# A change to a kernel

A Trainium2 kernel in raw Bass. Each change is traced through the code before it is run; then its result is given, and at the end why.

## The inputs

From the reference program:

~~~python
D_MODEL = 1024
BATCH = 1
SEQ = 256
DEPTH = 2
GRID_W = 64
Q_BLOCK = 128
EPS = 1e-6
MIN_FORGET = 1e-20
A_HEADS = 6
A_KV_HEADS = 2
A_GROUP = A_HEADS // A_KV_HEADS
A_HEAD_DIM = 64
A_AXIS_DIM = A_HEAD_DIM // 2
ROPE_THETA = 10000.0
A_WIDTH = A_HEADS * A_HEAD_DIM
A_KV_WIDTH = A_KV_HEADS * A_HEAD_DIM
B_HEADS = 4
B_HEAD_DIM = 48
B_V_DIM = 2 * B_HEAD_DIM
B_QK_WIDTH = B_HEADS * 2 * B_HEAD_DIM
B_WIDTH = B_HEADS * B_V_DIM
C_HEADS = 4
C_KEY_DIM = 64
C_VAL_DIM = 64
C_KEY_WIDTH = C_HEADS * C_KEY_DIM
C_VAL_WIDTH = C_HEADS * C_VAL_DIM
C_CHUNK = 16
D_MIX = A_WIDTH + B_WIDTH + C_VAL_WIDTH
IN_SPLITS = (A_WIDTH, A_KV_WIDTH, A_KV_WIDTH,
             B_QK_WIDTH, B_QK_WIDTH, B_WIDTH,
             C_KEY_WIDTH, C_KEY_WIDTH, C_KEY_WIDTH, C_VAL_WIDTH, C_VAL_WIDTH)
IN_COLS = A_WIDTH + 2 * A_KV_WIDTH + 2 * B_QK_WIDTH + B_WIDTH + 3 * C_KEY_WIDTH + 2 * C_VAL_WIDTH
D_FF = 2816
CONV_W = 3
HEAD_DIM = 64
D_MIX_2 = D_MODEL
D_FF_2 = 2752
NEG_INF = -1e30
def setup_inputs(seed=0):
    out = dict(first_inputs(seed))
    for name, value in second_inputs(seed + 1).items():
        if name != "x":
            out[name + "_2"] = value
    return out
def setup_inputs(seed=0):
    import zlib
    import numpy as np
    out = dict(_drawn_inputs(seed))
    spreads = {}
    factors = {'a_q_norm': 8.0,
     'a_k_norm': 8.0,
     'b_q_norm': 4.32,
     'b_k_norm': 4.499,
     'b_sub_norm': 4.035,
     'c_lb_logits': 3.246,
     'c_out_norm': 6.294,
     'conv_b': 3.641,
     'ev_conv_b_2': 4.69,
     'ev_ln_g_2': 3.803,
     'ev_ln_b_2': 22.419,
     'ev_q_norm_g_2': 8.0,
     'ev_k_norm_g_2': 8.0,
     'ev_sinks_2': 200.0,
     'od_q_norm_g_2': 8.0,
     'od_k_norm_g_2': 8.0,
     'od_pool_scale_2': 9.214}
    for name, (base, spread) in spreads.items():
        noise = np.random.default_rng([zlib.crc32(name.encode()), seed]).standard_normal(out[name].shape)
        drawn = base * np.exp(spread * noise) if base else spread * noise
        out[name] = __import__('jax').numpy.asarray(drawn.astype(out[name].dtype))
    for name, factor in factors.items():
        out[name] = (out[name] * factor).astype(out[name].dtype)
    return out
~~~

## The kernel

This version passes the check below. Parts that the changes do not touch are left out, as marked.

~~~python
import math
import numpy as np
P = 128
D = 1024
SEQ = 256
DC = D // P
FC = 22
KD = FC // 2
RING = 4
EPS = 1e-6
LOWEST = -3.0e38
PHASES = [("mix1", 0), ("ffn1", 0), ("mix1", 1), ("ffn1", 1), ("ffn2", 0), ("even", 0),
# ... lines 13 to 19 left out
PRM = {}
def _prm_layout():
    at = 0
    for name, n in [("n1", 2 * 8), ("nf", 2 * 8), ("n2", 6 * 8), ("cw", 2 * 3 * FC), ("cb", 2 * FC), ("aq", 2), ("ak", 2),
                    ("bq", 2), ("bk", 2), ("lb", 4), ("ecw", 31 * 4), ("ecb", 4), ("lng", 4), ("lnb", 4),
                    ("eq", 1), ("ek", 1), ("oq", 1), ("ok", 1), ("ps", 4)]:
        PRM[name] = at
        at += n
    return at
NPRM = _prm_layout()
# ... lines 30 to 34 left out
LEVELS = [1, 2, 4, 8, 16, 32, 64]
def shape_constants():
# ... lines 37 to 43 left out
    row, col = t // 64, t % 64
# ... lines 45 to 47 left out
    pos = np.where(axis[:, None] == 0, row[None, :], col[None, :]).astype(np.float32)
# ... lines 49 to 70 left out
def build_program(nc, xin, wa, wb, prm_d, row_d, const_d, bias_d, mask_d, pw_d, out):
# ... lines 72 to 78 left out
    U0 = [sum(UNITS[k] for k, _ in PHASES[:n]) for n in range(NPH + 1)]
    NU = U0[-1]
    is_mix = [k in IN_UNITS for k, _ in PHASES]
    F0 = [FC * sum(not m for m in is_mix[:n]) for n in range(NPH)]
    G0 = [FC * sum(k == "ffn1" for k, _ in PHASES[:n]) for n in range(NPH)]
    B0 = [FC * sum(k == "ffn2" for k, _ in PHASES[:n]) for n in range(NPH)]
    Y0 = [sum(IN_UNITS.get(k, 0) for k, _ in PHASES[:n]) for n in range(NPH)]
# ... lines 86 to 89 left out
    with ctx:
        def sb(name, shape, dt=f32, c=ctx):
            return c.enter_context(nc.sbuf_tensor(name, shape, dt))
        def sem(name):
            return ctx.enter_context(nc.semaphore(name))
# ... lines 95 to 102 left out
        prm = sb("prm", [P, NPRM])
# ... lines 104 to 126 left out
        with ExitStack() as turn:
            dg = sb("dg", [P, 31, P], f32, turn)
# ... lines 129 to 132 left out
        gb = [ctx.enter_context(nc.psum_tensor(f"gb{n}", [P, 512], f32)) for n in range(4)]
        mb = [ctx.enter_context(nc.psum_tensor(f"mb{n}", [P, 512], f32)) for n in range(4)]
# ... lines 135 to 142 left out
        operand = (y[:, 15 * SEQ:17 * SEQ], y[:, 17 * SEQ:19 * SEQ])
        ident = con[:, C_ID:C_ID + P]
        ones = con[:, C_ONE:C_ONE + P]
        def yc(c, n=1):
            return y[:, c * SEQ:(c + n) * SEQ]
# ... lines 148 to 153 left out
        def col(name, n=0):
            return prm[:, PRM[name] + n:PRM[name] + n + 1]
# ... lines 156 to 175 left out
        s_dch, s_pch = sem("vector_step"), sem("gpsimd_step")
# ... lines 177 to 180 left out
        OWN = {"mix1": ("rotated roped attn_copied mix_psum mix_sbuf gate_sigs gates_ready k_packed level_scores diag_copied level_copied totals q_up k_up stats "
                        "stats_log stats_rsd c_copied").split(),
               "even": "sigmoids diagonals operands taps_multiplied convolved ln_operand ln_sum ln_log ln_rsd ln_out ln_sig".split(), "odd": ["mix_psum", "pooled"]}
# ... lines 184 to 215 left out
        SQ0 = [DC + len(ACT_SQUARES) * sum(is_mix[:n - 1]) if n else 0 for n in range(NPH)]
        def row0(hs, t):
            return sum(len(h.rows) for h in hs[:t])
        NL = len(LEVELS)
        W = {"mix1": [(1, "sqr", 0), (3, "sum", 0), (3, "norm", 0), (3, "sqr", 1), (5, "sum", 1), (5, "norm", 1),
                      (6, "rotate", 0), (6, "rope", 0), (7, "rotate", 1), (7, "rope", 1), (8, "turn", 0),
                      (9, "attn", 0), (10, "attn", 1), (11, "attn", 2), (12, "attn", 3), (13, "attn", 4), (13, "gsig", 0),
                      (14, "attn", 5), (14, "gates", 0), (15, "gates", 1), (16, "level", 0), (17, "turn", 1), (17, "level", 1), (18, "turn", 2),
                      (18, "level", 2), (19, "level", 3), (19, "turn", 3), (20, "level", 4), (20, "turn", 4), (20, "sqr", 2),
                      (21, "level", 5), (21, "sum", 2), (21, "norm", 2), (22, "level", 6), (22, "sqr", 3), (23, "sum", 3),
                      (23, "attn", 6), (23, "level", 7), (23, "norm", 3), (24, "level", 8), (24, "sqr", 4), (25, "sum", 4),
                      (25, "norm", 4), (25, "attn", 7), (25, "sqr", 5), (26, "sum", 5), (26, "cout", 0), (26, "norm", 5)] +
                     [(26, "attn", 8), (26, "kout", 0), (26, "attn", 9), (26, "kout", 1), (26, "attn", 10), (26, "kout", 2), (26, "attn", 11),
                      (26, "kout", 3), (26, "kout", 4), (26, "attn", 12), (26, "ksplit", -1), (26, "kout", 5), (26, "kout", 6), (26, "attn", 13)] +
                     [(26, "kout", q) for q in range(7, 12)] + [(26, "post", 0)],
# ... lines 231 to 240 stand in the diff
                      (14, "ln", 5), (14, "ksplit", 0), (14, "attn", 11), (14, "ksplit", 1)],
             "odd": [(2, "turn", 0), (4, "turn", 1), (5, "sqr", 0), (6, "sum", 0), (6, "norm", 0), (7, "sqr", 1), (8, "sum", 1),
                     (8, "norm", 1), (8, "attn", 0), (9, "sqr", 2), (9, "attn", 1), (10, "sum", 2), (10, "norm", 2),
                     (10, "attn", 2), (11, "sqr", 3), (11, "attn", 3), (12, "sum", 3), (12, "norm", 3), (12, "attn", 4),
                     (13, "attn", 5), (14, "attn", 6), (14, "pool", 0), (15, "attn", 7), (15, "pool", 1), (16, "kout", 0),
                     (16, "kout", 1), (16, "kout", 2), (16, "kout", 3), (16, "attn", 8), (16, "pool", 2), (16, "attn", 9), (16, "kout", 4), (16, "kout", 5), (16, "kout", 6), (16, "kout", 7), (16, "pool", 3), (16, "ksplit", 0),
                     (16, "attn", 10), (16, "kout", 8), (16, "kout", 9), (16, "kout", 10), (16, "kout", 11), (16, "ksplit", 1), (16, "attn", 11), (16, "ksplit", 2)]}
        def outputs(kind, what, t):
            if what == "attn":
                hs = heads(kind)
                return 1 if 4 <= t < len(hs) + 4 and hs[t - 4].chunk is not None and t % 2 == 1 else 0
            if what == "ln":
                return 4 if t == 4 else 0
# ... lines 254 to 262 left out
        def sums_of(o):
            return gb[o % 4][:, o // 4 * SEQ:(o // 4 + 1) * SEQ]
# ... lines 265 to 269 left out
        def taps_of(part):
            return range(8 * part, min(31, 8 * part + 8))
# ... lines 272 to 279 left out
        def placed(kind, what):
            return sum(w == what and g >= 0 for _, w, g in W[kind])
        K0 = [(DC - 1) * sum(is_mix[:n]) for n in range(NPH)]
        X0 = [DC * sum(not m for m in is_mix[:n]) for n in range(NPH)]
        T0 = [16 * sum(is_mix[:n + 1]) for n in range(NPH)]
        block = ctx.enter_context(nc.Block())
        @block.sync
        def _(sp):
            sp.dma_start(raw[:, 0, 0:DC * P], wa[0, :, :]).then_inc(s_raw[0], 16)
            sp.dma_start(prm[:, :], prm_d).then_inc(s_prm, 16)
# ... lines 290 to 299 left out
            def load(i, slot, src, width):
                if not isinstance(i, int) or i >= RING:
                    sp.wait_ge(s_lo, i - (RING - 1))
                sp.dma_start(raw[:, slot, 0:width], src).then_inc(s_raw[slot], 16)
# ... lines 304 to 333 left out
        def _(pool):
            steps = [0]
            def link(ins):
                steps[0] += 1
                ins.then_inc(s_pch, 1)
                pool.wait_ge(s_pch, steps[0])
            nc.gpsimd.memset(gs[:, :, :], 0.0).then_inc(s_eps, 1)
            nc.gpsimd.memset(eps[:, :], EPS).then_inc(s_eps, 1)
            def norm(n):
                for c in range(DC):
                    pool.wait_ge(s_xo, DC * (n - 1) + c + 1)
                    xc = x[:, c * SEQ:(c + 1) * SEQ]
                    if c == 0:
                        link(nc.gpsimd.tensor_tensor(acc[:, :], xc, xc, ALU.mult))
                    else:
# ... lines 349 to 352 left out
                        else:
                            link(nc.gpsimd.tensor_tensor(square, xc, xc, ALU.mult))
                        ins = nc.gpsimd.tensor_tensor(acc[:, :], acc[:, :], square, ALU.add)
                        if c < DC - 1:
                            link(ins)
                        else:
                            ins.then_inc(s_acc, 1)
            def square(m, n, g, group):
# ... lines 361 to 365 left out
                nc.gpsimd.tensor_tensor(sq[:, 0:w], yc(c, len(gains)), yc(c, len(gains)), ALU.mult).then_inc(m["qk_squared"], 1)
            def key_level(m, b):
                w = LEVELS[b]
                src, dst, nblk = tt[b % 2], tt[(b + 1) % 2], SEQ // w
                step = src.shape[-1]
# ... lines 371 to 376 left out
                for hp in range(2):
                    kv = view(kk[:, hp, 0, 0:1], [[2 * w, nblk // 2], [SEQ + w, 2], [1, w]])
                    tot = view(src[:, 3 * hp + 1, 1:2], [[2, nblk // 2], [step - 1, 2], [0, w]])
                    ins = nc.gpsimd.tensor_tensor(kv, kv, tot, ALU.mult)
                ins.then_inc(m["k_up"], 1)
                if b < NL - 1:
# ... lines 383 to 385 left out
                    nc.gpsimd.tensor_tensor(view(dst[:, 0, 0:1], [[dst.shape[-1], 6], [1, nblk // 2]]),
                                            view(src[:, 0, 0:1], [[step, 6], [2, nblk // 2]]),
                                            view(src[:, 0, 1:2], [[step, 6], [2, nblk // 2]]),
                                            ALU.mult).then_inc(m["totals"], 1)
            def pool_chunk(m, c, n):
# ... lines 391 to 395 left out
                link(nc.gpsimd.tensor_copy(qqf[:, 8:8 + SEQ], yc(12 + c)))
                for k in range(c + 1):
                    a, b = bufs[k % 2], bufs[(k + 1) % 2]
                    link(nc.gpsimd.tensor_tensor(b[:, 8:8 + SEQ], a[:, 8:8 + SEQ], a[:, 8 - 2 ** k:8 - 2 ** k + SEQ], ALU.add))
# ... lines 400 to 402 left out
                link(nc.gpsimd.tensor_tensor(p[:, 16:SEQ], sums[:, 24:8 + SEQ], view(inv, [[0, SEQ - 16]]), ALU.mult))
                nc.gpsimd.tensor_tensor(p, p, yc(12 + c), ALU.subtract).then_inc(m["pooled"], 1)
            for n, (kind, l) in enumerate(PHASES):
                if n:
                    norm(n)
                if is_mix[n]:
                    for _, what, g in W[kind]:
                        if what == "sqr":
# ... lines 411 to 415 left out
                else:
                    F, G = F0[n], G0[n]
                    pool.wait_ge(s_rs, n + 1)
                    with pool.Fori(0, FC // 2) as it:
                        for j in range(2):
# ... lines 421 to 425 left out
                            part = ds(it * (2 * SEQ) + j * SEQ, SEQ)
                            pool.wait_ge(s_guh, it * 2 + (F + j + 1))
                            nc.gpsimd.tensor_tensor(gul[:, part], gu[:, j, :], guh[:, part].bitcast(f32),
                                                    ALU.subtract).then_inc(s_gul, 1)
        @block.scalar
        def _(act):
# ... lines 432 to 439 left out
            def gain_hi(n, c):
                if n < NPH:
# ... lines 442 to 444 left out
                    g = PRM[gain] + g0
                    if isinstance(c, int):
                        part, at0 = slice(c * SEQ, (c + 1) * SEQ), slice(g + c, g + c + 1)
                    else:
                        part, at0 = ds(c * SEQ, SEQ), ds(c + g, 1)
                    nc.scalar.activation(hh[:, part], x[:, part], ACT.Copy, scale=prm[:, at0]).then_inc(s_hh, 1)
# ... lines 451 to 455 left out
            def norm(n):
# ... lines 457 to 462 left out
            def softmax_exp(m, hs, t):
                h = hs[t]
                for k in range(len(h.rows)):
# ... lines 466 to 469 left out
                    for qt in range(2):
                        cs = slice(qt * SEQ, (qt + 1) * SEQ)
                        o = 2 * (r % 4) + qt
                        src = mb[r % 2][:, cs] if h.bias is None else pr[:, r % 6, cs]
                        acc_out = None if h.cnt is not None else small[:, 8 + o:9 + o]
                        ins = nc.scalar.activation(pr[:, r % 6, cs], src, ACT.Exp, bias=small[:, o:o + 1], scale=h.d ** -0.5,
# ... lines 476 to 516 left out
            def do(what, g, m, n, kind, l):
                if what == "sum":
# ... lines 519 to 528 left out
                elif what == "attn":
                    attention(m, kind, heads(kind), g)
                elif what == "gsig":
                    act.wait_ge(s_y, Y0[n] + M1_CG + 2)
                    nc.scalar.activation(atf[:, 0:8 * SEQ], yc(M1_CQ, 8), ACT.Sigmoid).then_inc(m["gate_sigs"], 1)
                    roots()
                elif what == "level":
                    if g == 0:
                        pack_keys(m, 1)
                        act.wait_ge(m["level_scores"], 1)
                        for b in range(2):
                            nc.scalar.activation(square_blocks(b), level_bank(gb[2 + b]), ACT.Copy).then_inc(m["diag_copied"], 1)
                    elif g < NL:
                        pack_keys(m, g + 1)
                    elif g == NL + 1:
                        act.wait_ge(m["level_scores"], NL + 2)
                        for b in range(2):
                            nc.scalar.activation(cross_blocks(b), level_bank(gb[2 + b]), ACT.Copy).then_inc(m["diag_copied"], 1)
                elif what == "cout":
                    act.wait_ge(m["mix_psum"], 1)
                    nc.scalar.activation(tmo[:, :, 384:640], pair(gb[2][:, :]), ACT.Copy).then_inc(m["c_copied"], 1)
# ... lines 550 to 554 left out
                    for k, (c, w) in enumerate([(3, 2), (5, 2), (7, 1)]):
                        act.wait_ge(m["mix_psum"], k + 2)
                        nc.scalar.activation(mc(mh, c, w), mb[(0, 1, 3)[k]][:, 0:w * SEQ], ACT.Copy).then_inc(m["mix_hi"], 1)
                elif what == "sig":
                    act.wait_ge(s_y, Y0[n] + 2 * g + 2)
                    nc.scalar.activation(yc(2 * g + 1), yc(2 * g + 1), ACT.Sigmoid).then_inc(m["sigmoids"], 1)
                    if g == 3:
                        roots()
                elif what == "diag":
                    if g >= 4:
                        act.wait_ge(m["taps_multiplied"], g - 3)
                    for k in taps_of(g % 4):
                        last = nc.scalar.activation(dg[:, k, :], ident, ACT.Copy, scale=col("ecw", 31 * (2 * (g // 4) + 1) + k))
# ... lines 568 to 574 stand in the diff
                    nc.scalar.activation(rstd[:, :], MISC[:, 0:SEQ], ACT.Ln, bias=eps[:, 0:1], scale=1.0 / 512).then_inc(m["ln_log"], 1)
                    act.wait_ge(m["ln_log"], 1)
                    nc.scalar.activation(rstd[:, :], rstd[:, :], ACT.Exp, scale=-0.5).then_inc(m["ln_rsd"], 1)
                elif what == "ln" and g == 4:
                    for c in range(4):
                        act.wait_ge(m["ln_out"], c + 1)
                        nc.scalar.activation(yc(2 * c + 1), yc(2 * c), ACT.Silu, bias=col("lnb", c)).then_inc(m["ln_sig"], 1)
                    for c in range(4):
                        act.wait_ge(m["ln_sig"], c + 1)
                        nc.scalar.activation(mc(mh, c), yc(2 * c + 1), ACT.Copy).then_inc(m["mix_hi"], 1)
                elif what == "ksplit":
                    split_next(U0[n] + IN_UNITS[kind] + g + RING)
                elif what == "pool":
                    act.wait_ge(m["mix_psum"], g + 1)
                    nc.scalar.activation(mc(mh, 4 + g), MISC[:, 0:SEQ], ACT.Copy, scale=col("ps", g)).then_inc(m["mix_hi"], 1)
# ... lines 590 to 606 left out
            def feed_forward(n, kind, l):
                F, C, U, conv = F0[n], G0[n], U0[n], kind == "ffn1"
                def up(it, j, last, both=False):
# ... lines 610 to 618 left out
                    if both:
                        act.wait_ge(s_pe, i + 1)
                        nc.scalar.activation(low[0:HALF, j, 0, :], gb[2 * j][0:HALF, SEQ:2 * SEQ], ACT.Copy).then_inc(s_gl, 1)
                        nc.scalar.activation(low[HALF:P, j, 1, :], gb[2 * j][HALF:P, SEQ:2 * SEQ], ACT.Copy).then_inc(s_vl, 1)
# ... lines 623 to 628 left out
                    if not conv:
                        act.wait_ge(s_pe, i + 1)
                        nc.scalar.activation(low[:, j, 0, :], gb[2 * j][:, SEQ:2 * SEQ], ACT.Copy).then_inc(s_gl, 1)
# ... lines 632 to 634 left out
                    if conv:
                        nc.scalar.activation(tap[:, j, :], gate, ACT.Identity,
                                             bias=prm[:, ds(it * 2 + (PRM["cb"] + l * FC + j), 1)],
                                             scale=prm[:, ds(it * 2 + (PRM["cw"] + (3 * l + 1) * FC + j), 1)]).then_inc(s_tap, 1)
                    else:
                        nc.scalar.activation(tap[:, j, :], gate, ACT.Silu).then_inc(s_tap, 1)
                    if conv:
# ... lines 642 to 645 left out
                    nc.scalar.activation(low[:, j, 1, :], gb[2 * j + 1][:, SEQ:2 * SEQ], ACT.Copy).then_inc(s_vl, 1)
# ... lines 647 to 688 left out
            for n, (kind, l) in enumerate(PHASES):
                norm(n)
# ... lines 691 to 695 left out
        def _(dve):
            steps = [0]
            def link(ins):
                steps[0] += 1
                ins.then_inc(s_dch, 1)
                dve.wait_ge(s_dch, steps[0])
            def link_second(ins):
                steps[0] += 1
                ins.then_inc(s_dch, 1)
                dve.wait_ge(s_dch, steps[0] - 1)
# ... lines 706 to 712 left out
            def gain_lo(n, c):
                if n < NPH:
                    dve.wait_ge(s_hh, c + (DC * n + 1))
                    gain, g0 = norm_gain(n)
                    g = PRM[gain] + g0
                    if isinstance(c, int):
                        part, at0 = slice(c * SEQ, (c + 1) * SEQ), slice(g + c, g + c + 1)
                    else:
                        part, at0 = ds(c * SEQ, SEQ), ds(c + g, 1)
                    nc.vector.scalar_tensor_tensor(out=hl[:, part], in0=x[:, part], scalar=prm[:, at0],
                                                   in1=hh[:, part].bitcast(f32), op0=ALU.mult, op1=ALU.subtract).then_inc(s_hl, 1)
            def start_values():
# ... lines 725 to 728 left out
                l0, l1 = prm[:, PRM["lb"]:PRM["lb"] + 2], prm[:, PRM["lb"] + 2:PRM["lb"] + 4]
                link(nc.vector.tensor_tensor(par[:, 16:18], l0, l1, ALU.max))
# ... lines 731 to 733 left out
                link(nc.vector.tensor_tensor(prod, view(row[:, 0:1], [[96, 4], [1, 48]]),
# ... lines 735 to 737 left out
                link(nc.vector.tensor_tensor(par[:, 16:18], par[:, 8:10], par[:, 10:12], ALU.add))
                link(nc.vector.reciprocal(par[:, 18:20], par[:, 16:18]))
                nc.vector.tensor_tensor(par[:, 0:2], par[:, 8:10], par[:, 18:20], ALU.mult)
                link(nc.vector.tensor_tensor(par[:, 2:4], par[:, 10:12], par[:, 18:20], ALU.mult))
                link(nc.vector.tensor_tensor(par[:, 4:6], par[:, 0:2], par[:, 2:4], ALU.add))
                link(nc.vector.tensor_tensor(par[:, 20:22], par[:, 0:2], par[:, 0:2], ALU.subtract))
                link(nc.vector.tensor_tensor(par[:, 22:24], par[:, 4:6], par[:, 0:2], ALU.subtract))
                link(nc.vector.tensor_scalar(par[:, 20:24], par[:, 20:24], 0.0, None, ALU.max))
                link(nc.vector.tensor_scalar(par[:, 24:28], par[:, 20:24], -1.0, 1.0, ALU.mult, ALU.add))
                for l in range(2):
                    for h in heads("mix1"):
                        if h.bias is not None:
                            nc.vector.tensor_scalar(bqs[:, 4 * l + h.h:4 * l + h.h + 1], col("bq", l), 1.0 / h.bias, None, ALU.mult)
                    lam0 = 0.8 - 0.6 * math.exp(-0.3 * l)
                    link(nc.vector.tensor_tensor(par[:, 28 + l:29 + l], par[:, 13 + 2 * l:14 + 2 * l],
                                                 par[:, 12 + 2 * l:13 + 2 * l], ALU.subtract))
                    link(nc.vector.tensor_scalar(par[:, 28 + l:29 + l], par[:, 28 + l:29 + l], lam0, None, ALU.subtract))
            def norm(n):
                dve.wait_ge(s_rs, n + 1)
            def head_norm(m, g, kind, l):
                c, gains, _ = qk_groups(kind, l)[g]
                dve.wait_ge(m["qk_rsd"], g + 1)
                for k, (name, at0) in enumerate(gains):
                    gain = col(name, at0) if name != "bq" else bqs[:, 4 * l + (c - M1_B) // 2:4 * l + (c - M1_B) // 2 + 1]
                    ins = nc.vector.scalar_tensor_tensor(out=yc(c + k), in0=yc(c + k), scalar=gain,
                                                         in1=sq[:, k * SEQ:(k + 1) * SEQ], op0=ALU.mult, op1=ALU.mult)
                ins.then_inc(m["qk_normed"], 1)
            def rope(m, g):
                def both(at0):
                    return view(con[:, at0:at0 + 1], [[0, 2], [1, SEQ]])
                yv, tmp = pair(yc(2 * g, 2)), pair(ptb[:, 0, :])
                dve.wait_ge(m["rotated"], g + 1)
                nc.vector.tensor_tensor(tmp, pair(MISC[:, :]), both(C_SIN), ALU.mult)
                link(nc.vector.tensor_tensor(yv, yv, both(C_COS), ALU.mult))
                nc.vector.tensor_tensor(yv, yv, tmp, ALU.add).then_inc(m["roped"], 1)
            def gates(m, l, part):
                e, t0 = atf[:, 0:8 * SEQ], tt[0]
                if part == 1:
                    for hp in range(2):
                        nc.vector.tensor_scalar(kk[:, hp, :, :], t0[:, 3 * hp + 1:3 * hp + 3, :], -1.0, 1.0, ALU.mult, ALU.add)
                        last = nc.vector.tensor_tensor(qq[:, hp, :, :], t0[:, 3 * hp:3 * hp + 2, :],
                                                       view(yc(M1_CQ + hp)[:, 0:1], [[0, 2], [1, SEQ]]), ALU.mult)
# ... lines 780 to 782 left out
                nc.vector.tensor_tensor(yc(M1_CQ, 2), yc(M1_CQ, 2), e[:, 0:2 * SEQ], ALU.mult)
                nc.vector.tensor_tensor(yc(M1_CG, 2), yc(M1_CG, 2), e[:, 6 * SEQ:8 * SEQ], ALU.mult)
                for hp in range(2):
                    lb, rest = par[:, 20 + 2 * l + hp:21 + 2 * l + hp], par[:, 24 + 2 * l + hp:25 + 2 * l + hp]
                    for slot, src in ((0, 4 + hp), (1, 2 + hp), (2, 4 + hp)):
                        last = nc.vector.tensor_scalar(t0[:, 3 * hp + slot, :], e[:, src * SEQ:(src + 1) * SEQ], rest, lb,
                                                       ALU.mult, ALU.add)
                link(last)
                link(nc.vector.tensor_scalar(t0[:, :, :], t0[:, :, :], 1e-20, None, ALU.max))
            def convolve(m, c, part):
                taps = PRM["ecw"] + 31 * c
                val, gate = yc(2 * c), yc(2 * c + 1)
                if part == 0:
                    dve.wait_ge(m["sigmoids"], c + 1)
                    if c == 0:
                        nc.vector.memset(qqf[:, 0:30], 0.0)
                    link(nc.vector.tensor_tensor(qqf[:, 30:30 + SEQ], val, gate, ALU.mult))
                    nc.vector.tensor_scalar(val, qqf[:, 0:SEQ], prm[:, taps:taps + 1], col("ecb", c), ALU.mult, ALU.add)
                    link(nc.vector.tensor_scalar(gate, qqf[:, 1:1 + SEQ], prm[:, taps + 1:taps + 2], None, ALU.mult))
                for k in range(max(2, 8 * part), min(31, 8 * part + 8)):
                    s = (val, gate)[k % 2]
                    link_second(nc.vector.scalar_tensor_tensor(out=s, in0=qqf[:, k:k + SEQ], scalar=prm[:, taps + k:taps + k + 1],
                                                               in1=s, op0=ALU.mult, op1=ALU.add))
# ... lines 806 to 811 stand in the diff
                nc.vector.memset(operand[g][:, 0:30], 0.0)
                nc.vector.tensor_tensor(operand[g][:, 30:30 + SEQ], yc(2 * c), yc(2 * c + 1), ALU.mult).then_inc(m["operands"], 1)
            def layer_norm(m, g):
                if g == 1:
                    dve.wait_ge(m["ln_sum"], 1)
                    for c in range(4):
# ... lines 818 to 824 stand in the diff
                    for c in range(4):
                        nc.vector.scalar_tensor_tensor(out=yc(2 * c), in0=yc(2 * c), scalar=col("lng", c), in1=rstd[:, :],
                                                       op0=ALU.mult, op1=ALU.mult).then_inc(m["ln_out"], 1)
                elif g == 5:
                    done = before("even", "ln", 4)
                    for c in range(4):
                        dve.wait_ge(m["mix_hi"], done + c + 1)
                        nc.vector.tensor_tensor(mc(ml, c), yc(2 * c + 1), mc(mh, c).bitcast(f32), ALU.subtract).then_inc(m["mix_lo"], 1)
            def row_max(m, hs, t):
                h = hs[t]
                for k in range(len(h.rows)):
                    r = row0(hs, t) + k
                    o = 2 * (r % 4)
                    dve.wait_ge(m["scores"], r + 1)
                    s, scale = mb[r % 2][:, :], h.d ** -0.5
                    if h.bias is not None:
                        if r >= 6:
                            dve.wait_ge(m["probs_turned"], row_owner(hs, r - 6) + 1)
                        for qt in range(2):
                            cs = slice(qt * SEQ, (qt + 1) * SEQ)
                            last = nc.vector.tensor_tensor_reduce(out=pr[:, r % 6, cs], in0=tab[:, cs], in1=s[:, cs], scale=h.bias,
                                                                  scalar=LOWEST, op0=ALU.add, op1=ALU.max,
                                                                  accum_out=small[:, 16 + o + qt:17 + o + qt])
                        link(last)
                    else:
                        link(nc.vector.reduce_max(small[:, 16 + o:18 + o], pair(s), axis=AX.X))
                    if h.sink is not None:
                        link(nc.vector.tensor_scalar(small[:, 16 + o:18 + o], small[:, 16 + o:18 + o], scale,
# ... lines 853 to 855 left out
            def normalise(m, hs, t, l):
# ... lines 857 to 861 left out
                if h.cnt is not None:
                    for qt in range(2):
                        p1 = pr[:, r % 6, qt * SEQ:(qt + 1) * SEQ]
                        last = nc.vector.tensor_tensor_reduce(out=p1, in0=p1, in1=tab[:, 512 + qt * SEQ:512 + (qt + 1) * SEQ], scale=1.0,
                                                              scalar=0.0, op0=ALU.mult, op1=ALU.add,
                                                              accum_out=sums[:, qt:qt + 1])
                    link(last)
                if h.sink is not None:
                    link(nc.vector.tensor_tensor(sums, sums, small[:, 24 + o:26 + o], ALU.add))
                link(nc.vector.reciprocal(small[:, 80 + o:80 + o + 2 * nr], sums))
                if nr == 2:
                    link(nc.vector.tensor_scalar(small[:, 82 + o:84 + o], small[:, 82 + o:84 + o], par[:, 28 + l:29 + l], None, ALU.mult))
# ... lines 874 to 876 left out
                    link(last)
                for qt in range(2):
                    p1 = pr[:, r % 6, qt * SEQ:(qt + 1) * SEQ]
                    if nr == 2:
                        last = nc.vector.scalar_tensor_tensor(out=p1, in0=p1, scalar=small[:, 80 + o + qt:81 + o + qt],
                                                              in1=pr[:, (r + 1) % 6, qt * SEQ:(qt + 1) * SEQ], op0=ALU.mult, op1=ALU.add)
# ... lines 883 to 885 left out
            def level(m, v):
                b = v - 1
                w, src, nblk = LEVELS[b], tt[b % 2], SEQ // LEVELS[b]
# ... lines 889 to 891 left out
                for k in range(2):
                    nc.vector.copy_predicated(square_blocks(k), view(msk[:, b, 0:1], [[0, 2], [0, 2], [1, P]]),
                                              level_bank(gb[2 + k])).then_inc(m["level_copied"], 1)
                if b >= 1:
                    dve.wait_ge(m["totals"], b)
                for hp in range(2):
                    qv = view(qq[:, hp, 0, 0:1], [[2 * w, nblk // 2], [SEQ + w, 2], [1, w]])
                    tot = view(src[:, 3 * hp, 1:2], [[2, nblk // 2], [src.shape[-1] - 1, 2], [0, w]])
                    ins = nc.vector.tensor_tensor(qv, qv, tot, ALU.mult)
                ins.then_inc(m["q_up"], 1)
            def attention(m, kind, hs, t, l):
# ... lines 903 to 906 left out
                if outputs(kind, "attn", t):
                    j = (t - 4) // 2
                    c = hs[t - 4].chunk
                    dve.wait_ge(m["mix_hi"], before(kind, "attn", t) + 1)
                    nc.vector.tensor_tensor(mc(ml, c), mb[3][:, (j % 2) * SEQ:(j % 2 + 1) * SEQ],
                                            mc(mh, c).bitcast(f32), ALU.subtract).then_inc(m["mix_lo"], 1)
            def out_norms(m, l):
                dve.wait_ge(m["c_copied"], 1)
                dve.wait_ge(m["attn_copied"], 4)
                link(nc.vector.tensor_tensor(tms, tmo, tmo, ALU.mult))
# ... lines 917 to 921 left out
                link(last)
# ... lines 923 to 926 left out
                for tile in range(2):
                    for part, w, s0 in ((tmo[:, tile, 0:384], 96, 64 + 4 * tile), (tmo[:, tile, 384:640], 64, 72 + 4 * tile)):
                        pv = part.rearrange("p (h d) -> p h d", h=4)
                        last = nc.vector.tensor_tensor(pv, pv, view(small[:, s0:s0 + 1], [[1, 4], [0, w]]), ALU.mult)
                link(last)
# ... lines 932 to 936 left out
                link(last)
                nc.vector.tensor_tensor(tmo[:, :, 384:640], tmo[:, :, 384:640], tv[:, :, 768:1024], ALU.mult).then_inc(m["mix_sbuf"], 1)
                done = before("mix1", "post", 0)
                for g, (c, w) in enumerate([(3, 2), (5, 2), (7, 1)]):
                    dve.wait_ge(m["mix_hi"], done + g + 1)
                    nc.vector.tensor_tensor(mc(ml, c, w), mb[(0, 1, 3)[g]][:, 0:w * SEQ],
                                            mc(mh, c, w).bitcast(f32), ALU.subtract).then_inc(m["mix_lo"], 1)
            def do(what, g, m, n, kind, l):
                if what == "norm":
                    head_norm(m, g, kind, l)
                elif what == "rope":
                    rope(m, g)
                elif what == "gates":
                    gates(m, l, g)
                elif what == "conv":
# ... lines 952 to 957 stand in the diff
                    level(m, g)
                elif what == "post":
                    out_norms(m, l)
                elif what == "ln":
                    layer_norm(m, g)
                elif what == "ksplit":
                    split_next(U0[n] + IN_UNITS[kind] + g + RING)
                elif what == "pool":
                    dve.wait_ge(m["mix_hi"], before(kind, "pool", g) + 1)
                    nc.vector.scalar_tensor_tensor(out=mc(ml, 4 + g), in0=MISC[:, 0:SEQ], scalar=col("ps", g),
                                                   in1=mc(mh, 4 + g).bitcast(f32), op0=ALU.mult, op1=ALU.subtract).then_inc(m["mix_lo"], 1)
            def mixer(n, kind, l):
                m, nin = M[n], IN_UNITS[kind]
                dve.wait_ge(s_tab, T0[n])
                for u in range(nin + 1):
                    if u < nin:
                        dve.wait_ge(s_pe, U0[n] + u + 1)
                        nc.vector.tensor_tensor(yc(u), gb[bank_of(kind, u)][:, 0:SEQ], rstd[:, :], ALU.mult).then_inc(s_y, 1)
# ... lines 976 to 983 left out
                for o in range(DC + 1):
# ... lines 985 to 988 left out
                    if o < DC:
                        xc = x[:, o * SEQ:(o + 1) * SEQ]
                        nc.vector.tensor_tensor(xc, sums_of(o), xc, ALU.add).then_inc(s_xo, 1)
# ... lines 992 to 995 left out
            def feed_forward(n, kind, l):
                F, C, U, conv = F0[n], G0[n], U0[n], kind == "ffn1"
                def up(it, j, last, both=False):
                    p, i = it * 2 + (F + j), it * 4 + (U + 2 * j)
                    val, t = gb[2 * j + 1], tap[:, j, :]
# ... lines 1001 to 1006 left out
                    if both:
                        gate, t = gs[0:HALF, j, 1:SEQ + 1], tap[0:HALF, j, :]
                        dve.wait_ge(s_gl, it * 2 + (B0[n] + j + 1))
                        nc.vector.tensor_tensor(gate, gb[2 * j][0:HALF, 0:SEQ], low[0:HALF, j, 0, :], ALU.add).then_inc(s_gadd, 1)
# ... lines 1011 to 1015 left out
                        nc.vector.tensor_tensor(gu[0:HALF, j, :], gb[2 * j][HALF:P, 0:SEQ], low[HALF:P, j, 1, :],
                                                ALU.add).then_inc(s_vadd, 1)
# ... lines 1018 to 1022 left out
                    if not conv:
                        dve.wait_ge(s_gl, it * 2 + (B0[n] + j + 1))
                        nc.vector.tensor_tensor(gate, gb[2 * j][:, 0:SEQ], low[:, j, 0, :], ALU.add).then_inc(s_gadd, 1)
# ... lines 1026 to 1028 left out
                    else:
                        dve.wait_ge(s_pe, i + 1)
                        nc.vector.tensor_tensor(gate, gb[2 * j][:, 0:SEQ], rstd[:, :], ALU.mult).then_inc(s_gs, 1)
                        w0 = prm[:, ds(it * 2 + (PRM["cw"] + 3 * l * FC + j), 1)]
                        w2 = prm[:, ds(it * 2 + (PRM["cw"] + (3 * l + 2) * FC + j), 1)]
                        dve.wait_ge(s_tap, p + 1)
                        nc.vector.scalar_tensor_tensor(out=t, in0=gs[:, j, 0:SEQ], scalar=w0, in1=t,
                                                       op0=ALU.mult, op1=ALU.add).then_inc(s_c1, 1)
                        dve.wait_ge(s_c1, it * 2 + (C + j + 1))
                        nc.vector.scalar_tensor_tensor(out=t, in0=gs[:, j, 2:SEQ + 2], scalar=w2, in1=t,
                                                       op0=ALU.mult, op1=ALU.add).then_inc(s_conv, 1)
# ... lines 1040 to 1043 left out
                    nc.vector.tensor_tensor(gu[:, j, :], val[:, 0:SEQ], low[:, j, 1, :], ALU.add).then_inc(s_vadd, 1)
# ... lines 1045 to 1048 left out
                def down(it, j, last):
# ... lines 1050 to 1058 left out
                    nc.vector.scalar_tensor_tensor(out=xc, in0=gb[j][:, 0:SEQ], scalar=1.0 if conv else 0.5, in1=xc,
                                                   op0=ALU.mult, op1=ALU.add).then_inc(s_xa, 1)
                    dve.wait_ge(s_xa, it * 2 + (X0[n] + j + 1))
                    nc.vector.scalar_tensor_tensor(out=xc, in0=gb[j][:, SEQ:2 * SEQ], scalar=1.0 if conv else 0.5, in1=xc,
                                                   op0=ALU.mult, op1=ALU.add).then_inc(s_xo, 1)
# ... lines 1064 to 1089 left out
            for n, (kind, l) in enumerate(PHASES):
                norm(n)
# ... lines 1092 to 1096 left out
        def _(pe):
# ... lines 1098 to 1120 left out
            def norm(n):
# ... lines 1122 to 1132 left out
            def first_unit(n):
# ... lines 1134 to 1138 left out
                if PHASES[n][0] == "ffn2":
                    joined(i, i % RING, gb[0], DC, both_h, lambda k: mc(hh, k), True, True, ready)
                else:
                    tiles(i, i % RING, gb[0][:, 0:SEQ], DC, lambda k: mc(hh, k), lambda k: mc(hl, k), True, True, ready)
                if n == 0 or not is_mix[n - 1]:
                    norm(n)
            def sum_within(n):
                return (lambda k: norm(n) if k == SUM_AT else None) if is_mix[n - 1] else None
            reader = [None]
            def take_misc(sem, value):
                if reader[0] is not None:
                    pe.wait_ge(*reader[0])
                reader[0] = (sem, value)
            def level(m, v, n):
# ... lines 1153 to 1165 left out
                for i in range(2):
                    for h in range(4):
                        hp, b0 = h // 2, 64 * (h % 2)
                        part = slice(b0, b0 + 64)
                        o = gb[2 + h % 2][:, (2 * hp + i) * P:(2 * hp + i + 1) * P]
                        ts = slice(i * P, (i + 1) * P)
                        if v == 0:
                            q = y[part, (M1_CQ + hp) * SEQ + i * P:(M1_CQ + hp) * SEQ + (i + 1) * P]
                            nc.tensor.matmul(o, kk[part, hp, 0, ts], q, start=True, stop=False)
                            last = nc.tensor.matmul(o, kk[part, hp, 1, ts], q, start=False, stop=True)
                        elif v <= NL:
                            w = LEVELS[v - 1]
                            dims = [[2 * w, P // (2 * w)], [SEQ + w, 2], [1, w]]
                            last = nc.tensor.matmul(o, kc[v % 2][part, hp, ts],
                                                    view(qq[part, hp, 0, i * P:i * P + 1], dims), start=True, stop=True)
                        else:
                            last = nc.tensor.matmul(o, kk[part, hp, i, ts], qq[part, hp, 1 - i, (1 - i) * P:(2 - i) * P],
                                                    start=True, stop=True)
                last.then_inc(m["level_scores"], 1)
            def scores(m, kind, l, hs, t):
# ... lines 1186 to 1189 left out
                for k, (qc, kc_, b0) in enumerate(hs[t].rows):
                    r = row0(hs, t) + k
                    part = slice(b0, b0 + hs[t].d)
                    if r >= 2:
                        pe.wait_ge(m["maxima" if BIASED[kind][r - 2] else "exps"], r - 1)
                    for qt in range(2):
                        last = nc.tensor.matmul(mb[r % 2][:, qt * SEQ:(qt + 1) * SEQ],
                                                y[part, qc * SEQ + qt * P:qc * SEQ + (qt + 1) * P],
                                                y[part, kc_ * SEQ:(kc_ + 1) * SEQ], start=True, stop=True)
                    last.then_inc(m["scores"], 1)
            def turn_probs(m, hs, t):
                r = row0(hs, t) % 6
                pe.wait_ge(m["probs"], t + 1)
                take_misc(m["probsT"], t + 1)
# ... lines 1204 to 1208 left out
            def attend(m, kind, hs, t):
# ... lines 1210 to 1223 left out
                else:
                    j = t // 2
                    if j >= 1 and t % 2 == 0:
                        pe.wait_ge(m["mix_lo"], before(kind, "attn", 2 * j + 3) + 1)
# ... lines 1228 to 1231 left out
            def do(what, g, m, n, kind, l):
                if what == "sum":
                    w = len(qk_groups(kind, l)[g][1]) * SEQ
                    pe.wait_ge(m["qk_squared"], g + 1)
                    take_misc(m["qk_log"], g + 1)
                    nc.tensor.matmul(MISC[:, 0:w], con[:, C_BLK:C_BLK + P], sq[:, 0:w], start=True, stop=True).then_inc(m["qk_sums"], 1)
                elif what == "rotate":
                    pe.wait_ge(m["qk_normed"], g + 1)
                    take_misc(m["roped"], g + 1)
                    nc.tensor.matmul(MISC[:, :], con[:, C_PERM:C_PERM + P], yc(2 * g, 2), start=True, stop=True).then_inc(m["rotated"], 1)
                elif what == "turn":
# ... lines 1243 to 1246 left out
                    take_misc(m["v_tokens"], g + 1)
# ... lines 1248 to 1252 left out
                elif what == "attn":
# ... lines 1254 to 1262 left out
                elif what == "cout":
# ... lines 1264 to 1266 left out
                    for tile in range(2):
                        for h in range(4):
                            for s in range(2):
                                last = nc.tensor.matmul(gb[2][:, tile * SEQ + 64 * h:tile * SEQ + 64 * (h + 1)],
# ... lines 1271 to 1273 left out
                elif what == "post":
                    pe.wait_ge(m["mix_sbuf"], 1)
                    pe.wait_ge(s_y, Y0[n] + IN_UNITS[kind])
                    for k, (c, w) in enumerate([(3, 2), (5, 2), (7, 1)]):
                        for cc in range(w):
                            for tile in range(2):
                                at0 = (c - 3 + cc) * P
                                last = nc.tensor.transpose(mb[(0, 1, 3)[k]][:, cc * SEQ + tile * P:cc * SEQ + (tile + 1) * P],
                                                           tmo[:, tile, at0:at0 + P], ident)
                        last.then_inc(m["mix_psum"], 1)
                elif what == "taps":
                    c = g // 4
                    pe.wait_ge(m["operands"], c + 1)
                    pe.wait_ge(m["diagonals"], g + 1)
# ... lines 1288 to 1304 stand in the diff
                    last.then_inc(m["ln_sum"], 1)
                elif what == "kout":
                    out_rows(m, n, kind, g // 4, 2 * (g % 4), 2 * (g % 4) + 2)
                elif what == "pool":
                    pe.wait_ge(m["pooled"], g + 1)
                    take_misc(m["mix_lo"], before(kind, "pool", g) + 1)
                    nc.tensor.matmul(MISC[:, 0:SEQ], poolw[:, g, :], atf[:, g * SEQ:(g + 1) * SEQ], start=True,
                                     stop=True).then_inc(m["mix_psum"], 1)
            def operands_of(m, n, kind, r):
                pe.wait_ge(m["mix_lo"], (4, 4, 5, 5, 6)[r - 3] if kind == "mix1" and r >= 3 else r + 1)
            def out_block(n, kind, r, o):
                k = (o * LATE_ROWS + r - LATE) % DC if r >= LATE else o
                unit = LATE + (o * LATE_ROWS + r - LATE) // DC if r >= LATE else r
                c, slot = OUT_CHUNKS[kind][r], (U0[n] + IN_UNITS[kind] + unit) % RING
# ... lines 1319 to 1338 left out
            def mixer(n, kind, l):
                m, nin = M[n], IN_UNITS[kind]
                reader[0] = (s_lg, n + 1)
                for u in range(nin + 1):
# ... lines 1343 to 1345 left out
                    elif u < nin:
                        if freed_by(kind, u):
                            pe.wait_ge(s_y, Y0[n] + freed_by(kind, u))
                        tiles(i, i % RING, gb[bank_of(kind, u)][:, 0:SEQ], DC, lambda k: mc(hh, k), lambda k: mc(hl, k), True, True)
# ... lines 1350 to 1360 left out
            def feed_forward(n, kind, l):
                F, U = F0[n], U0[n]
                def up(it, j, first, units=2):
                    for k in range(units):
# ... lines 1365 to 1370 left out
                        slot, bank = (U + 2 * j + k) % RING, gb[2 * j + k]
# ... lines 1372 to 1383 left out
                def down(it, j, first):
                    for k in range(2):
# ... lines 1386 to 1388 left out
                        joined(it * 4 + b, b % RING, gb[j], KD,
# ... lines 1390 to 1426 left out
def kernel(**inputs):
# ... lines 1428 to 1471 left out
    prm = np.concatenate(
# ... lines 1473 to 1482 left out
    ins = {
        "x": a["x"][0].T.reshape(DC, P, SEQ).transpose(1, 0, 2).reshape(P, DC * SEQ),
        "wa": np.concatenate(wa, 0), "wb": np.concatenate(wb, 0), "prm": prm, "row": row[None, :],
# ... lines 1486 to 1495 left out
~~~

## The check

Each version is built for the chip and then run in the instruction-level simulator with its race detector on. The run must end, and the outputs must be finite and agree with the reference within bounds. A version can fail by a data race, a semaphore race, a deadlock, NaN or inf, wrong values, a read of memory that it has not written, or a refusal by the build. The simulator fills memory that was never written with NaN and refuses most reads of bytes that still belong to an earlier tile.

## Change 1, to the kernel above

~~~diff
--- before.py
+++ after.py
@@ -231,10 +231,10 @@
              "even": [(1, "sig", 0), (1, "diag", 0), (2, "conv", 0), (2, "diag", 1), (3, "sig", 1), (3, "operand", 0),
                       (3, "conv", 1), (3, "diag", 2), (4, "conv", 2), (4, "diag", 3), (5, "sig", 2), (5, "conv", 3), (6, "taps", 0), (6, "taps", 1), (6, "conv", 8), (7, "sig", 3), (7, "taps", 2), (7, "operand", 1),
                       (7, "conv", 9), (8, "taps", 3), (8, "conv", 10), (8, "diag", 4), (9, "turn", 0), (9, "convolved", 0),
-                      (9, "conv", 11), (9, "diag", 5), (10, "diag", 6), (11, "sqr", 0), (11, "diag", 7), (12, "taps", 4),
+                      (9, "conv", 11), (9, "diag", 5), (11, "sqr", 0), (12, "taps", 4),
                       (12, "sum", 0), (12, "norm", 0), (12, "sqr", 1), (13, "attn", 0), (13, "sum", 1), (13, "norm", 1),
-                      (13, "sqr", 2), (13, "taps", 5), (14, "attn", 1), (14, "sum", 2), (14, "norm", 2), (14, "attn", 2),
-                      (14, "taps", 6), (14, "attn", 3), (14, "taps", 7), (14, "attn", 4), (14, "convolved", 1),
+                      (13, "sqr", 2), (13, "taps", 5), (13, "rest", 0), (13, "rest", 1), (14, "attn", 1), (14, "sum", 2), (14, "norm", 2), (14, "rest", 2), (14, "attn", 2),
+                      (14, "rest", 3), (14, "rest", 4), (14, "attn", 3), (14, "rest", 5), (14, "attn", 4), (14, "rest", 6), (14, "rest", 7),
                       (14, "attn", 5), (14, "ln", 0), (14, "ln", 1), (14, "attn", 6), (14, "ln", 2), (14, "attn", 7), (14, "kout", 0),
                       (14, "attn", 8), (14, "kout", 1), (14, "kout", 2), (14, "ln", 3), (14, "attn", 9), (14, "kout", 3),
                       (14, "kout", 4), (14, "ln", 4), (14, "kout", 5), (14, "attn", 10), (14, "kout", 6), (14, "kout", 7),
@@ -568,7 +568,7 @@
                     last.then_inc(m["diagonals"], 1)
                 elif what == "convolved":
                     c = 2 * g + 1
-                    act.wait_ge(m["taps_multiplied"], 4 * g + 4)
+                    act.wait_ge(m["taps_multiplied"], 4)
                     nc.scalar.activation(yc(2 * c), gb[3][:, 0:SEQ], ACT.Identity, bias=col("ecb", c)).then_inc(m["convolved"], 1)
                 elif what == "ln" and g == 2:
                     act.wait_ge(m["ln_sum"], 2)
@@ -806,6 +806,20 @@
                 dve.wait_ge(s_dch, steps[0])
                 if part == 3:
                     nc.vector.tensor_tensor(val, val, gate, ALU.add).then_inc(m["ln_operand"], 1)
+            def rest_of_taps(m, part):
+                taps, src = PRM["ecw"] + 31 * 3, operand[1]
+                if part == 0:
+                    nc.vector.tensor_scalar(yc(6), src[:, 16:16 + SEQ], prm[:, taps + 16:taps + 17], col("ecb", 3), ALU.mult, ALU.add)
+                    link(nc.vector.tensor_scalar(yc(7), src[:, 17:17 + SEQ], prm[:, taps + 17:taps + 18], None, ALU.mult))
+                for k in range(max(18, 16 + 2 * part), min(31, 18 + 2 * part)):
+                    acc_k = yc(6 + k % 2)
+                    link_second(nc.vector.scalar_tensor_tensor(out=acc_k, in0=src[:, k:k + SEQ], scalar=prm[:, taps + k:taps + k + 1],
+                                                               in1=acc_k, op0=ALU.mult, op1=ALU.add))
+                if part == 7:
+                    dve.wait_ge(s_dch, steps[0])
+                    link(nc.vector.tensor_tensor(yc(6), yc(6), yc(7), ALU.add))
+                    dve.wait_ge(m["taps_multiplied"], 6)
+                    nc.vector.tensor_tensor(yc(6), gb[3][:, 0:SEQ], yc(6), ALU.add).then_inc(m["ln_operand"], 1)
             def operand_of(m, g):
                 c = 2 * g + 1
                 dve.wait_ge(m["sigmoids"], c + 1)
@@ -818,7 +832,7 @@
                         last = nc.vector.scalar_tensor_tensor(out=yc(2 * c), in0=MISC[:, 0:SEQ], scalar=-1.0 / 512,
                                                               in1=yc(2 * c), op0=ALU.mult, op1=ALU.add)
                     last.then_inc(m["ln_operand"], 1)
-                    dve.wait_ge(m["ln_operand"], 3)
+                    dve.wait_ge(m["ln_operand"], 4)
                     nc.vector.tensor_tensor(every_other(1), every_other(0), every_other(0), ALU.mult).then_inc(m["ln_operand"], 1)
                 elif g == 3:
                     dve.wait_ge(m["ln_rsd"], 1)
@@ -952,6 +966,8 @@
                     convolve(m, g // 4, g % 4)
                 elif what == "operand":
                     operand_of(m, g)
+                elif what == "rest":
+                    rest_of_taps(m, g)
                 elif what == "attn":
                     attention(m, kind, heads(kind), g, l)
                 elif what == "level" and 1 <= g <= NL:
@@ -1288,17 +1304,16 @@
                     if g == 4:
                         pe.wait_ge(m["convolved"], 1)
                     for k in taps_of(g % 4):
-                        last = nc.tensor.matmul(gb[3][:, 0:SEQ], dg[:, k, :], operand[c][:, k:k + SEQ], start=k == 0, stop=k == 30)
+                        last = nc.tensor.matmul(gb[3][:, 0:SEQ], dg[:, k, :], operand[c][:, k:k + SEQ], start=k == 0, stop=k == (30 if c == 0 else 15))
                     last.then_inc(m["taps_multiplied"], 1)
                 elif what == "ln" and g == 0:
-                    pe.wait_ge(m["ln_operand"], 2)
-                    pe.wait_ge(m["convolved"], 2)
-                    take_misc(m["ln_operand"], 3)
+                    pe.wait_ge(m["ln_operand"], 3)
+                    take_misc(m["ln_operand"], 4)
                     for c in range(4):
                         last = nc.tensor.matmul(MISC[:, 0:SEQ], ones, yc(2 * c), start=c == 0, stop=c == 3)
                     last.then_inc(m["ln_sum"], 1)
                 elif what == "ln" and g == 2:
-                    pe.wait_ge(m["ln_operand"], 4)
+                    pe.wait_ge(m["ln_operand"], 5)
                     take_misc(m["ln_log"], 1)
                     for c in range(4):
                         last = nc.tensor.matmul(MISC[:, 0:SEQ], ones, yc(2 * c + 1), start=c == 0, stop=c == 3)
~~~

### Trace

1. The hunks in order.
   - W["even"]: `diag` 6 and 7, `taps` 6 and 7 and `convolved` 1 go. `rest` 0 to 7 come in at slots 13 and 14.
   - ACT `convolved`: the wait constant becomes 4.
   - DVE `rest_of_taps`: reads `operand[1]` (y chunks 17 and 18), `prm` and `gb[3]`; writes `yc(6)` and `yc(7)`; uses s_dch, taps_multiplied and ln_operand.
   - DVE `layer_norm` g == 1: waits for ln_operand 4, was 3.
   - DVE `do`: dispatches `rest`.
   - PE `taps`: `stop` moves to k = 15 for c = 1. PE `ln` 0 waits for ln_operand 3, drops the convolved wait, and takes MISC until 4. PE `ln` 2 waits for 5.

2. Are all 31 taps of channel 3 used exactly once? PE `taps` 4 gives taps_of(0) = 0..7 and `taps` 5 gives 8..15. In `rest` 0, `yc(6)` starts from tap 16 with bias `col("ecb", 3)` and `yc(7)` from tap 17. The loop there is range(max(18, 16), min(31, 18)), which is empty. Part 1 runs 18, 19; part 4 runs 24, 25; part 6 runs 28, 29; part 7 runs range(30, min(31, 32)) = 30. Together these are 0..30 once each. The weight column is 31*3 + k. The diagonals use 31*(2*(g//4)+1)+k, which for g = 4, 5 is also 31*3 + k. The bias was added by `convolved` 1 and is now added once in part 0.

3. Bounds and legality. `operand[1]` is 512 columns wide; the last slice is 30:286, inside the 30 + 256 written by `operand_of`. The final add has one PSUM input, `gb[3][:, 0:SEQ]`, and one SBUF input. The Trainium skill's PSUM page permits VectorE at most one tensor input from PSUM, so this is legal. The other inputs are full 128-partition SBUF tensors starting at partition 0.

4. Does `rest` 0 read `operand[1]` before it has landed? The writers are DVE's memset and `tensor_tensor(operand[g][:, 30:30 + SEQ] ...)` in (7, "operand", 1), which increments m["operands"] and is not linked. The Trainium skill's VectorE page warns that DRAIN alone does not make a same-engine read-after-write safe, so a wait is needed. After it on the same queue come (7, conv 9), (8, conv 10) and (9, conv 11), whose `link_second` calls wait on steps issued after the operand write. ACT/DVE queues are strict FIFO, and conv 11 part 3 also executes `dve.wait_ge(s_dch, steps[0])`. The read is several waited-for instructions later, so it is ordered.

5. Are `yc(6)` and `yc(7)` free at slot 13? Their last readers are the same `operand_of(1)`, on DVE and finished per step 4. ACT wrote `yc(7)` in `sig` 3, and `operand_of` waited for `sigmoids` at c + 1 = 4. No printed PE reader touches either before `ln` 0. Previously ACT `convolved` 1 wrote `yc(6)`; that writer is gone.

6. The two-accumulator chain. Part 0: the tap 16 write is unlinked and tap 17 is linked; the wait for its step N covers both in queue order. Tap 18 takes N+1 and waits for N. Tap 19 takes N+2 and waits for N+1, so tap 18 is done before tap 20 reads `yc(6)`. Tap 20 waits for N+2, so tap 19 is done before tap 21. Does other work between parts break this? Attention and head-norm links only raise the same `steps` counter and wait for still later values, so the distance only grows. At part 7, tap 30's `link_second` is followed by `dve.wait_ge(s_dch, steps[0])`, covering both accumulators; the sum is linked before the PSUM add. Every increment of s_dch comes from DVE, so no wait can be met by another engine.

7. ln_operand totals. conv part 3 of channel 0 makes 1, conv 11 (channel 2, part 3) makes 2, `rest` 7 makes 3, the mean subtraction makes 4, the square makes 5. All come from DVE in queue order. PE `ln` 0 waits for 3, MISC is released at 4 by the mean subtraction that reads MISC, DVE waits for 4 before squaring, and PE `ln` 2 waits for 5. The counts agree.

8. Removed wait `pe.wait_ge(m["convolved"], 2)`. It covered `yc(6)`, `yc(2)` and the evacuation of `gb[3]`. `yc(6)` is now behind ln_operand 3. `yc(2)` is written by ACT `convolved` 0, and PE `taps` 4 still executes `pe.wait_ge(m["convolved"], 1)` earlier on its queue. DVE's in-place change of `yc(2)` in `ln` 1 follows ln_sum, which follows that wait. Closed.

9. `gb[3]`. DVE waits for taps_multiplied 6 before reading; PE increments are `taps` 0..5, so 6 is the end of tap 15, and the accumulation is complete. The next printed user is `kout`, where `sums_of(3)` is `gb[3]`. Every `kout` stands after PE `ln` 0, which waits for ln_operand 3, posted by the very add that reads `gb[3]`. So no bank conflict follows. `start` remains at k = 0 for each channel, and `taps` 4 begins only after ACT drained channel 1.

10. Can the new order deadlock? DVE `rest` 7 needs `taps` 5, which needs diagonals 6 and operands 2. ACT diag 5 needs taps_multiplied 2. All stand earlier in W: diag 5 at slot 9, `taps` 5 at slot 13. PE `attn` 4 and 5 do not need `rest` except through DVE's queue order, and `rest` 7 waits only on a PE item already ahead of `attn` 1. No cycle appears. The ACT constant 4 equals the former 4*0 + 4.

11. Other effects of the removed blocks. `before("even", "ln", ...)` depends on `outputs`, whose fallthrough is left out, as are the SP lines and lines setting up M. Whether any counts `convolved` 2, taps_multiplied 8 or `rest` is not visible. The one printed count on taps_multiplied beyond these, `diag`'s g - 3, peaks at 2. Whether another tile takes y chunks 17 and 18 late is equally not visible; the printed lines show no such writer.

12. Forecast: no fault is found on any printed line. The riskiest access is DVE's read of `gb[3]` with its later overwrite by `kout`, closed by `dve.wait_ge(m["taps_multiplied"], 6)` and `pe.wait_ge(m["ln_operand"], 3)`. The result differs from the old one only in fp32 summation order and rounding. A pass is expected.

Verdict before the run: it passes the check (chance of passing: 88 in 100).

### Result

The version passed the check. It also gave the right result on a Trainium2 chip.

## Why change 1 passed

A near version failed with a data race:

~~~text
RaceCondition: Single-core race (core 0)
READ(y) without proper synchronization with prior op WRITE(y) which is DVE instruction #1279, but this READ is only synchronized with DVE instructions through #1275.
Prior Instruction I-6368 : DVE TensorScalarPtr wait:S[even0_ln_sum]>=1 out=[dt.float32@y_set:[[6656, 128], [1, 256]]] in=[dt.float32@mb2_set:[[512, 128], [1, 256]], -0.001953125, dt.float32@y_set:[[6656, 128], [1, 256]]] op0=AluOpType.mult reverse0=False op1=AluOpType.add reverse1=False apply_transpose=False is_tensor_scalar_addr=False is_scalar_tensor_tensor=True is_tensor_tensor_scan=False negate_second_output=False 
[cut]
~~~

From that version to this one:

~~~diff
--- before.py
+++ after.py
@@ -833,5 +833,5 @@
                                                               in1=yc(2 * c), op0=ALU.mult, op1=ALU.add)
                     last.then_inc(m["ln_operand"], 1)
-                    dve.wait_ge(m["ln_operand"], 3)
+                    dve.wait_ge(m["ln_operand"], 4)
                     nc.vector.tensor_tensor(every_other(1), every_other(0), every_other(0), ALU.mult).then_inc(m["ln_operand"], 1)
                 elif g == 3:
~~~

It holds because the square in `layer_norm` g == 1 waits for the right count of `m["ln_operand"]`.

`rest_of_taps` part 7 adds an increment. The sequence is now 1 from conv part 3 of channel 0, 2 from conv 11, 3 from the add out of `gb[3]`, 4 from the last mean subtraction, and 5 from the square. `dve.wait_ge(m["ln_operand"], 4)` therefore covers all four in-place writes `out=yc(2 * c)` before `every_other(0)` is read.

In the near version that wait still said 3, which the part 7 add had already met. The wait then ordered nothing after the subtractions. The message names such a subtraction as the prior write: DVE #1279, a scalar_tensor_tensor on `y` with factor -0.001953125 (that is -1.0 / 512), reading `mb2` and carrying `S[even0_ln_sum]>=1`. The read is synchronized only through #1275, a DVE instruction that stands before that subtraction. The reader is cut off; likely it is the square.

The deciding rule is in the Trainium skill's VectorE page: queue order and DRAIN do not make a same-engine read-after-write safe. The message shows the checker enforcing it.

The trace in hindsight. The forecast was right. Step 7 decided it: it recounted `ln_operand` as 1 to 5 and matched the waits for 3, 4 and 5, including "DVE waits for 4 before squaring", the line in which the near version differs.

One false detail, harmless to the result: step 6 says "Attention and head-norm links only raise the same `steps` counter", but `head_norm` as printed makes no `link` call; it only increments `m["qk_normed"]`.

Step 6's remark on attention, step 9's claim about the next user of `gb[3]` (with `bank_of` left out) and step 11 rested in part on left-out lines. The passing run settles step 11's doubts about unseen counts and a late writer of the operand chunks, and the chip result agrees.

To carry over. When a change adds an increment to a shared counting semaphore, recount every later wait on it, including a wait by the engine that makes the increments, because a stale count can be met before the same-engine write it was meant to cover.
